# A change to a kernel

A Trainium2 kernel in Tile. Each change is traced through the code before it is run; then its result is given, and at the end why.

## The inputs

From the reference program:

~~~python
D_MODEL = 1024
BATCH = 1
SEQ = 2048
DEPTH = 1
D_INNER = D_MODEL
HEAD_DIM = 64
N_HEADS = D_INNER // HEAD_DIM
N_MIXERS = 2
GRID_W = 64
NA_ROWS = 8
NA_COLS = 16
NA_QBLOCK = 16
NA_KBLOCK = NA_QBLOCK + NA_COLS
DIL_PAIRS = ((128, 1), (512, 4), (2048, 16))
N_DIL_GROUPS = len(DIL_PAIRS)
RMS_EPS = 1e-6
NEG_INF = -1e30
kernel_name = "hybrid_natten_dilated_encoder"
_drawn_inputs = setup_inputs
def setup_inputs(seed: int = 0) -> dict:
    key = jax.random.key(seed)
    ks = jax.random.split(key, 10)
    f32 = jnp.float32
    n_in_a = 4 * D_INNER
    n_in_b = (3 * N_DIL_GROUPS + 1) * D_INNER
    return {
        "x": jax.random.normal(ks[0], (BATCH, SEQ, D_MODEL), f32),
        "norm_0": 1.0 + 0.02 * jax.random.normal(ks[1], (D_MODEL,), f32),
        "w_in_0": jax.random.normal(ks[2], (D_MODEL, n_in_a), f32) * D_MODEL ** -0.5,
        "rpb_0": 0.02 * jax.random.normal(ks[3], (N_HEADS, 2 * NA_ROWS - 1, 2 * NA_COLS - 1), f32),
        "w_out_0": jax.random.normal(ks[4], (D_INNER, D_MODEL), f32) * D_INNER ** -0.5,
        "norm_1": 1.0 + 0.02 * jax.random.normal(ks[5], (D_MODEL,), f32),
        "w_in_1": jax.random.normal(ks[6], (D_MODEL, n_in_b), f32) * D_MODEL ** -0.5,
        "w_out_1": jax.random.normal(ks[7], (D_INNER, D_MODEL), f32) * D_INNER ** -0.5,
        "norm_f": 1.0 + 0.02 * jax.random.normal(ks[8], (D_MODEL,), f32),
    }
def setup_inputs(seed=0):
    import zlib
    import numpy as np
    out = dict(_drawn_inputs(seed))
    spreads = {}
    factors = {'norm_0': 8.0, 'rpb_0': 24.106, 'norm_f': 8.985}
    for name, (base, spread) in spreads.items():
        noise = np.random.default_rng([zlib.crc32(name.encode()), seed]).standard_normal(out[name].shape)
        drawn = base * np.exp(spread * noise) if base else spread * noise
        out[name] = __import__('jax').numpy.asarray(drawn.astype(out[name].dtype))
    for name, factor in factors.items():
        out[name] = (out[name] * factor).astype(out[name].dtype)
    return out
~~~

## The kernel

This version passes the check below.

~~~python
from contextlib import ExitStack
import numpy as np
import concourse.bass as bass
import concourse.tile as tile
from concourse import mybir
from concourse._compat import with_exitstack
from concourse.masks import make_identity
F32 = mybir.dt.float32
F32R = mybir.dt.float32r
BF16 = mybir.dt.bfloat16
AF = mybir.ActivationFunctionType
OP = mybir.AluOpType
PSUM = bass.MemoryType.PSUM
DRAM = bass.MemoryType.DRAM
S, D, H, HD = 2048, 1024, 16, 64
ROWS, GW, KH, KW = 32, 64, 8, 16
NK = D // 128
NU = 4 * D // 256
NP = H // 2
RPB_ROWS, RPB_W = 26, 32
EPS = 1e-6
NEG = -1e30
KEY_ROWS = [(0, 11), (4, 19), (12, 27), (20, 32)]
KEY_COLS = [(0, 24), (8, 40), (24, 56), (40, 64)]
ROW_TYPE = [0, 1, 1, 2]
COL_TYPE = [0, 1, 1, 2]
TYPE_ROWS = [(0, 11), (-4, 11), (-4, 8)]
TYPE_COLS = [(0, 24), (-8, 24), (-8, 16)]
MASK_N = [[(u1 - u0) * (v1 - v0) for v0, v1 in TYPE_COLS] for u0, u1 in TYPE_ROWS]
MASK_ALL = sum(sum(n) for n in MASK_N)
def mask_table():
    out = []
    for t, (u0, u1) in enumerate(TYPE_ROWS):
        T = (0, 1, 3)[t]
        for c, (v0, v1) in enumerate(TYPE_COLS):
            C = (0, 1, 3)[c]
            qr = T * 8 + np.arange(8)[:, None, None, None]
            qc = C * 16 + np.arange(16)[None, :, None, None]
            kr = T * 8 + np.arange(u0, u1)[None, None, :, None]
            kc = C * 16 + np.arange(v0, v1)[None, None, None, :]
            rs = np.clip(qr - KH // 2, 0, ROWS - KH)
            cs = np.clip(qc - KW // 2, 0, GW - KW)
            ok = (kr >= rs) & (kr < rs + KH) & (kc >= cs) & (kc < cs + KW)
            out.append(np.where(ok, 0.0, NEG).astype(np.float32).reshape(128, -1))
    return np.concatenate(out, axis=1)
def blocks(T):
    r0, r1 = KEY_ROWS[T]
    out = []
    for g in range(r0 // 4, (r1 + 3) // 4):
        halves = [h for h in range(2) if abs(2 * T + h - g) <= 1]
        out.append((g, 4 * g - r0, min(4, r1 - 4 * g), halves[0] * 64, len(halves) * 64))
    return out
def rstd(nc, y, total, m, t):
    nc.vector.tensor_scalar(m, total, 1.0 / D, EPS, op0=OP.mult, op1=OP.add)
    nc.scalar.activation(t, m, AF.Sqrt)
    nc.vector.reciprocal(t, t)
    nc.vector.tensor_tensor(y, t, t, OP.mult)
    nc.vector.tensor_tensor(y, y, m, OP.mult)
    nc.vector.tensor_scalar(y, y, -0.5, 1.5, op0=OP.mult, op1=OP.add)
    nc.vector.tensor_tensor(y, y, t, OP.mult)
@with_exitstack
def build(ctx, tc, x, xt, wg, rpb, w_out, n0, nf, masks, out):
    nc = tc.nc
    ctx.enter_context(tc.manual_schedule())
    dram = ctx.enter_context(tc.tile_pool(name="dram", bufs=1, space=DRAM))
    q_hi = [dram.tile([128, S], F32, name=f"q_hi{p}") for p in range(NP)]
    q_lo = [dram.tile([128, S], F32, name=f"q_lo{p}") for p in range(NP)]
    k_hi = [dram.tile([128, S], F32, name=f"k_hi{p}") for p in range(NP)]
    k_lo = [dram.tile([128, S], F32, name=f"k_lo{p}") for p in range(NP)]
    sgd = [dram.tile([128, S], F32, name=f"sgd{p}") for p in range(NP)]
    vd = [dram.tile([2, 4, GW, 8, 128], F32, name=f"vd{u}") for u in range(4)]
    eb = dram.tile([128, H, 480], F32, name="eb")
    one = ctx.enter_context(tc.tile_pool(name="one", bufs=1))
    wide = ctx.enter_context(tc.tile_pool(name="wide", bufs=16))
    slim = ctx.enter_context(tc.tile_pool(name="slim", bufs=36))
    tiny = ctx.enter_context(tc.tile_pool(name="tiny", bufs=4))
    banks = ctx.enter_context(tc.tile_pool(name="banks", bufs=8, space=PSUM))
    def big(shape, dt, name):
        return wide.tile(shape, dt, name=name, tag="wide")
    def row(n, dt, name):
        return slim.tile([128, n], dt, name=name, tag="slim")
    def bank(n, name):
        return banks.tile([128, n], F32, name=name, tag="bank")
    ident = one.tile([128, 128], F32, name="ident")
    make_identity(nc, ident)
    ones = one.tile([128, 128], F32, name="ones")
    nc.vector.memset(ones, 1.0)
    mk = one.tile([128, MASK_ALL], BF16, name="mk")
    rt = one.tile([128, 16], F32, name="rt")
    g0 = one.tile([128, NK], F32, name="g0")
    nc.sync.dma_start(g0, n0)
    def spread_bias(r):
        for c in range(16):
            nc.sync.dma_start(eb[r * 16 + c],
                              bass.AP(tensor=rpb.tensor, offset=rpb.offset + (8 - r) * RPB_W + 7 - c + RPB_W,
                                      ap=[[RPB_ROWS * RPB_W, H], [1, 480]]))
    def load_masks():
        for o in range(0, MASK_ALL, 512):
            n = min(512, MASK_ALL - o)
            t = row(n, F32, "mraw")
            nc.sync.dma_start(t, masks[:, o:o + n])
            nc.scalar.activation(mk[:, o:o + n], t, AF.Copy)
    hh, hl = {}, {}
    rb = [None] * 4
    raws, wh, wl, acc = {}, {}, {}, {}
    lo_engine = [nc.vector]
    def load_x(k, c):
        t = row(512, F32, "xraw")
        nc.sync.dma_start(t, xt[k * 128:(k + 1) * 128, c * 512:(c + 1) * 512])
        raws["x", k, c] = t
    def load_w(u, j):
        t = row(512, F32, "wraw")
        nc.sync.dma_start(t.rearrange("p (k c) -> p k c", c=256), wg[u, :, 2 * j:2 * j + 2, :])
        raws["w", u, j] = t
    def split_w(u, j):
        if j == 0:
            wh[u] = big([128, NK, 256], F32R, "wh")
            wl[u] = big([128, NK, 256], F32R, "wl")
        t = raws.pop(("w", u, j)).rearrange("p (k c) -> p k c", c=256)
        s = slice(2 * j, 2 * j + 2)
        nc.scalar.activation(wh[u][:, s], t, AF.Copy)
        lo_engine[0].tensor_tensor(wl[u][:, s], t, wh[u][:, s].bitcast(F32), OP.subtract)
    def split_x(k, c):
        t = raws["x", k, c]
        if c == 0:
            hh[k, c] = row(512, F32R, "hh")
            hl[k, c] = row(512, F32R, "hl")
        elif k % 4 == 0:
            a, b = big([128, 4, 512], F32R, "hhw"), big([128, 4, 512], F32R, "hlw")
            for i in range(4):
                hh[k + i, c], hl[k + i, c] = a[:, i], b[:, i]
        if c and k % 2:
            nc.vector.tensor_scalar(hh[k, c], t, g0[:, k:k + 1], None, op0=OP.mult)
        else:
            nc.scalar.activation(hh[k, c], t, AF.Copy, scale=g0[:, k:k + 1])
        nc.vector.scalar_tensor_tensor(hl[k, c], t, g0[:, k:k + 1], hh[k, c].bitcast(F32),
                                       op0=OP.mult, op1=OP.subtract)
        if c:
            square(k, c)
    def square(k, c):
        t = raws.pop(("x", k, c))
        if k == 0:
            acc[c] = row(512, F32, "acc")
            nc.scalar.activation(acc[c], t, AF.Square)
        else:
            sq = row(512, F32, "sq")
            nc.scalar.activation(sq, t, AF.Square)
            nc.gpsimd.tensor_tensor(acc[c], acc[c], sq, OP.add)
    def stats(c):
        p = bank(16, "prt")
        for i in range(4):
            nc.tensor.matmul(p[:, i:i + 1], acc[c][:, i * 128:(i + 1) * 128], ones[:, :1], start=True, stop=True)
        m = tiny.tile([128, 4], F32, name="m")
        t = tiny.tile([128, 4], F32, name="t")
        rstd(nc, rt[:, 4 * c:4 * c + 4], p[:, :4], m, t)
        dg = row(512, F32, "dg")
        for i in range(4):
            nc.gpsimd.tensor_scalar(dg[:, i * 128:(i + 1) * 128], ident, rt[:, 4 * c + i:4 * c + i + 1], 1.0,
                                    op0=OP.mult, op1=OP.mult)
        return dg
    def spread_rstd(c, dg):
        p = bank(512, "prb")
        nc.tensor.matmul(p, ones, dg, start=True, stop=True)
        rb[c] = row(512, F32, "rb")
        nc.scalar.activation(rb[c], p, AF.Copy)
    def tiled(t):
        return t.rearrange("p (r C c) -> p C r c", r=8, c=16)
    def blocked(t):
        return t.rearrange("p (C r c) -> p C r c", r=8, c=16)
    def group(u, a, c):
        p = bank(512, "pp")
        cols = slice(a * 128, a * 128 + 128)
        order = (lambda t: t) if u // 4 == 1 else tiled
        for k in range(NK):
            nc.tensor.matmul(p, wh[u][:, k, cols], order(hh[k, c]), start=(k == 0), stop=False)
        for k in range(NK):
            nc.tensor.matmul(p, wh[u][:, k, cols], order(hl[k, c]), start=False, stop=False)
            nc.tensor.matmul(p, wl[u][:, k, cols], order(hh[k, c]), start=False, stop=(k == NK - 1))
        return p
    def first_groups(u):
        ps = [bank(512, "pp") for _ in range(2)]
        for k in range(NK):
            for a, p in enumerate(ps):
                w = slice(a * 128, a * 128 + 128)
                nc.tensor.matmul(p, wh[u][:, k, w], tiled(hh[k, 0]), start=(k == 0), stop=False)
                nc.tensor.matmul(p, wh[u][:, k, w], tiled(hl[k, 0]), start=False, stop=False)
                nc.tensor.matmul(p, wl[u][:, k, w], tiled(hh[k, 0]), start=False, stop=(k == NK - 1))
        return ps
    def evac(u, a, c, p):
        kind, hp = divmod(u, 4)
        hp = 2 * hp + a
        s = slice(c * 512, c * 512 + 512)
        tmp = row(512, F32, "tmp")
        if kind == 1:
            nc.vector.tensor_tensor(tmp, p, rb[c], OP.mult)
        else:
            nc.vector.tensor_tensor(blocked(tmp), blocked(p), tiled(rb[c]), OP.mult)
        if kind == 3:
            sg = row(512, F32, "sg")
            nc.scalar.activation(sg, tmp, AF.Silu)
            nc.sync.dma_start(sgd[hp][:, s], sg)
            return
        hi = row(512, F32R, "hi")
        lo = row(512, F32R, "lo")
        if kind == 0:
            nc.scalar.activation(hi, tmp, AF.Copy, scale=HD ** -0.5)
            nc.vector.scalar_tensor_tensor(lo, tmp, HD ** -0.5, hi.bitcast(F32), op0=OP.mult, op1=OP.subtract)
        else:
            nc.scalar.activation(hi, tmp, AF.Copy)
            nc.gpsimd.tensor_tensor(lo, tmp, hi.bitcast(F32), OP.subtract)
        dh, dl = (q_hi, q_lo) if kind == 0 else (k_hi, k_lo)
        nc.sync.dma_start(dh[hp][:, s], hi.bitcast(F32))
        nc.sync.dma_start(dl[hp][:, s], lo.bitcast(F32))
    def group_v(u, t):
        c, o = divmod(t, 4)
        o = slice(o * 128, o * 128 + 128)
        p = bank(256, "pv")
        for k in range(NK):
            nc.tensor.matmul(p, hh[k, c][:, o], wh[u][:, k], start=(k == 0), stop=False)
            nc.tensor.matmul(p, hh[k, c][:, o], wl[u][:, k], start=False, stop=False)
            nc.tensor.matmul(p, hl[k, c][:, o], wh[u][:, k], start=False, stop=(k == NK - 1))
        v = row(256, F32, "v")
        nc.scalar.activation(v, p, AF.Copy, scale=rt[:, t:t + 1])
        dst = vd[u - 8].rearrange("h r c g d -> g (r c) h d")[t // 2, t % 2 * 128:t % 2 * 128 + 128]
        nc.sync.dma_start(dst, v.rearrange("p (h d) -> p h d", h=2))
    KT, VT, QT, EM, SG, E = {}, {}, {}, {}, {}, {}
    og = {}
    def load_k(p):
        for s in range(2):
            t = big([128, S], F32R, f"kt{s}")
            KT[p, s] = t
            a, b = slice(s * 64, s * 64 + 64), slice(64 - s * 64, 128 - s * 64)
            nc.sync.dma_start(t[a].bitcast(F32), k_hi[p][a])
            nc.sync.dma_start(t[b].bitcast(F32), k_lo[p][a])
    def load_e(p):
        for s in range(2):
            t = row(480, F32, "e")
            E[p, s] = t.rearrange("p (u v) -> p u v", v=32)
            nc.sync.dma_start(t, eb[:, 2 * p + s])
    def load_v(p):
        VT[p] = [big([128, 2, 8, 128], F32, f"vt{i}") for i in range(2)]
        src = vd[p // 2][p % 2].rearrange("r c g d -> r c (g d)")
        for C, (c0, c1) in enumerate(KEY_COLS):
            nc.sync.dma_start(VT[p][C // 2][:4 * (c1 - c0), C % 2].rearrange("p g d -> p (g d)"), src[:, c0:c1])
    def load_q(p, T):
        s = slice(T * 512, T * 512 + 512)
        t = [row(512, F32R, n) for n in ("qa", "qb", "ql")]
        QT[p, T] = t
        for i in range(2):
            src = q_hi[p][i * 64:i * 64 + 64, s]
            nc.sync.dma_start(t[i].bitcast(F32), bass.AP(tensor=src.tensor, offset=src.offset,
                                                         ap=[[0, 2]] + [list(d) for d in src.ap]))
        nc.sync.dma_start(t[2].bitcast(F32), q_lo[p][:, s])
    def load_sg(p, T):
        SG[p, T] = row(512, F32, "sgt")
        nc.sync.dma_start(SG[p, T], sgd[p][:, T * 512:T * 512 + 512])
    todo = [[], []]
    def bias(p, ty):
        def add(s, cty):
            m0 = sum(sum(n) for n in MASK_N[:ty]) + sum(MASK_N[ty][:cty])
            (u0, u1), (v0, v1) = TYPE_ROWS[ty], TYPE_COLS[cty]
            n = MASK_N[ty][cty]
            t = row(n, F32, "em")
            EM[p, ty, cty, s] = t
            sh = lambda a: a.rearrange("p (u v) -> p u v", v=v1 - v0)
            (nc.vector if ty == 1 else nc.gpsimd).tensor_tensor(
                sh(t), E[p, s][:, u0 + 4:u1 + 4, v0 + 8:v1 + 8], sh(mk[:, m0:m0 + n]), OP.add)
        for cty in range(3):
            for s in range(2):
                todo[ty == 1].append((add, s, cty))
    def drain(*n):
        for q, m in zip(todo, n):
            for _ in range(min(m, len(q))):
                f, *a = q.pop(0)
                f(*a)
    steps = [(p, T, C) for p in range(NP) for T in range(4) for C in range(4)]
    N = len(steps)
    X, PT, O, ST = {}, {}, {}, {}
    def scores(i):
        p, T, C = steps[i]
        (r0, r1), (c0, c1) = KEY_ROWS[T], KEY_COLS[C]
        n = (r1 - r0) * (c1 - c0)
        qs = slice(C * 128, C * 128 + 128)
        pst = [bank(n, f"s{s}") for s in range(2)]
        keys = [KT[p, s].rearrange("p (r c) -> p r c", c=GW)[:, r0:r1, c0:c1] for s in range(2)]
        for s in range(2):
            nc.tensor.matmul(pst[s], QT[p, T][s][:, qs], keys[s], start=True, stop=False)
        for s in range(2):
            a = slice(s * 64, s * 64 + 64)
            nc.tensor.matmul(pst[s], QT[p, T][2][a, qs], keys[s][a], start=False, stop=True)
        ST[i] = st = tiny.tile([128, 6], F32, name="st")
        X[i] = [row(n, F32, f"x{s}") for s in range(2)]
        for s in range(2):
            nc.vector.tensor_tensor_reduce(X[i][s], pst[s], EM[p, ROW_TYPE[T], COL_TYPE[C], s], -1.0, 1e38,
                                           OP.add, OP.min, st[:, s:s + 1])
        for s in range(2):
            nc.scalar.activation(X[i][s], X[i][s], AF.Exp, bias=st[:, s:s + 1], scale=-1.0,
                                 accum_out=st[:, 2 + s:3 + s])
    def normalise(i):
        st = ST.pop(i)
        nc.vector.reciprocal(st[:, 4:6], st[:, 2:4])
        for s in range(2):
            nc.gpsimd.tensor_scalar(X[i][s], X[i][s], st[:, 4 + s:5 + s], 1.0, op0=OP.mult, op1=OP.mult)
    def transposes(i):
        p, T, C = steps[i]
        w = KEY_COLS[C][1] - KEY_COLS[C][0]
        PT[i] = {}
        xs = X.pop(i)
        bl = blocks(T)
        full = [b for b in bl if b[2] == 4]
        part = [b for b in bl if b[2] < 4]
        def turn(s, pp, o, blk):
            g, lr, nr, q0, nq = blk
            nc.tensor.transpose(pp[:nr * w, o:o + nq], xs[s][q0:q0 + nq, lr * w:(lr + nr) * w],
                                ident[q0:q0 + nq, q0:q0 + nq])
        t = [row(448 if s == 0 else 320, F32, f"ptb{s}") for s in range(2)]
        if part:
            pc = bank(128, "pc")
            for s in range(2):
                turn(s, pc, 64 * s, part[0])
                PT[i][s, part[0][0]] = (t[0], 320 + 64 * s)
        for s in range(2):
            pp = bank(320, f"pt{s}")
            o = 0
            for blk in full:
                turn(s, pp, o, blk)
                PT[i][s, blk[0]] = (t[s], o)
                o += blk[4]
            if s:
                nc.scalar.activation(t[s][:4 * w, :o], pp[:4 * w, :o], AF.Copy)
            else:
                if part:
                    k = part[0][2] * w
                    nc.scalar.activation(t[0][:k, 320:448], pc[:k], AF.Copy)
                nc.vector.tensor_copy(t[s][:4 * w, :o], pp[:4 * w, :o])
    def values(i):
        p, T, C = steps[i]
        if C == 0:
            O[p, T] = bank(512, "o")
        o = O[p, T]
        bl = sorted(blocks(T), key=lambda b: -b[4])
        w = KEY_COLS[C][1] - KEY_COLS[C][0]
        pts = PT.pop(i)
        for j, (g, lr, nr, q0, nq) in enumerate(bl):
            for s in range(2):
                t, at = pts[s, g]
                nc.tensor.matmul(o[s * 64:s * 64 + 64, C * 128 + q0:C * 128 + q0 + nq],
                                 VT[p][C // 2][:nr * w, C % 2, g, s * 64:s * 64 + 64],
                                 t[:nr * w, at:at + nq],
                                 start=(j == 0), stop=(j == len(bl) - 1), skip_group_check=True)
        if C == 3:
            if T == 0:
                og[p] = big([128, S], F32, "og")
            nc.vector.tensor_tensor(og[p][:, T * 512:T * 512 + 512], o, SG[p, T], OP.mult)
    oh, ol, wo = [], {}, {}
    def load_wo(m):
        if m < 2 * NK:
            k, j = divmod(m, 2)
            wo[m] = row(512, F32, "wo")
            nc.sync.dma_start(wo[m], w_out[k * 128:(k + 1) * 128, j * 512:j * 512 + 512])
    def split_wo(m):
        if m == 0:
            oh.extend(big([128, 2, D], F32R, "oh") for _ in range(4))
            load_wo(0)
            load_wo(1)
        load_wo(m + 2)
        k, j = divmod(m, 2)
        t = wo.pop(m)
        h = oh[k // 2][:, k % 2, j * 512:j * 512 + 512]
        nc.vector.tensor_copy(h, t)
        ol[k, j] = row(512, F32R, "ol")
        nc.gpsimd.tensor_tensor(ol[k, j], t, h.bitcast(F32), OP.subtract)
    def step(i):
        m = i - (N - 12)
        if 0 <= m < 16:
            split_wo(m)
        if i < N:
            p, T, C = steps[i]
            if C == 0:
                load_sg(p, T)
                if T + 1 < 4:
                    load_q(p, T + 1)
                elif p + 1 < NP:
                    load_q(p + 1, 0)
                if T == 1 and p + 1 < NP:
                    load_k(p + 1)
                    load_v(p + 1)
            if (T, C) in ((0, 0), (1, 1)):
                bias(p, ROW_TYPE[T + 1] if T == 0 else 2)
            elif (T, C) == (2, 1) and p + 1 < NP:
                load_e(p + 1)
            elif (T, C) == (3, 0) and p + 1 < NP:
                bias(p + 1, 0)
        if 0 <= i - 3 < N:
            transposes(i - 3)
        if i < N:
            scores(i)
        if 0 <= i - 1 < N:
            normalise(i - 1)
        drain(1, 1)
        if 0 <= i - 4 < N:
            values(i - 4)
    order = [12, 13, 14, 15, 8, 9, 10, 11]
    for i in range(4):
        order += [4 + i, i]
    items = []
    for k in range(NK):
        if k % 2 == 0:
            items.append((load_w, split_w, order[0], k // 2))
        items.append((load_x, split_x, k, 0))
    items += [(load_x, split_x, k, c) for c in range(1, 4) for k in range(NK)]
    items += [(load_w, split_w, u, j) for u in order[1:] for j in range(4)]
    AHEAD = 8
    for it in items[:AHEAD]:
        it[0](*it[2:])
    done = [0]
    def consume(n):
        for _ in range(n):
            if done[0] == len(items):
                return
            it = items[done[0]]
            it[1](*it[2:])
            done[0] += 1
            if done[0] + AHEAD - 1 < len(items):
                nx = items[done[0] + AHEAD - 1]
                nx[0](*nx[2:])
    z = row(512, BF16, "z")
    nc.gpsimd.memset(z, 0.0)
    zp = bank(512, "zp")
    for _ in range(10):
        nc.tensor.matmul(zp, z[:, :128], z, start=True, stop=True)
    consume(12)
    lo_engine[0] = nc.gpsimd
    for n, u in enumerate(order):
        if n == 1:
            load_masks()
        if 2 <= n < 10:
            spread_bias(n - 2)
        last = n + 1 == len(order)
        for c in range(4):
            if n == 0:
                if c == 0:
                    pa, pb = first_groups(u)
                    for k in range(NK):
                        square(k, 0)
                    consume(8)
                else:
                    pa = group(u, 0, c)
                    dg = stats(c - 1)
                    consume(8 if c < 3 else 4)
                    pb = group(u, 1, c)
                    spread_rstd(c - 1, dg)
                    evac(u, 0, c - 1, held[0])
                    evac(u, 1, c - 1, held[1])
                held = (pa, pb)
                continue
            consume(1)
            if n == 1 and c == 0:
                pa = group(u, 0, 0)
                dg = stats(3)
                pb = group(u, 1, 0)
                spread_rstd(3, dg)
                evac(order[0], 0, 3, held[0])
                evac(order[0], 1, 3, held[1])
                evac(u, 0, 0, pa)
                evac(u, 1, 0, pb)
                continue
            if u // 4 == 2:
                for i in range(4):
                    group_v(u, 4 * c + i)
            else:
                for a in range(2):
                    evac(u, a, c, group(u, a, c))
                    if last and c == 3 and a == 0:
                        step(1)
            if last and c == 0:
                load_e(0)
                load_q(0, 0)
                load_k(0)
                bias(0, 0)
            if last and c == 1:
                load_v(0)
                drain(6, 6)
            if last and c == 2:
                step(0)
    for i in range(2, N + 4):
        step(i)
    nfb = [row(512, F32, "nfb") for _ in range(2)]
    XR, G = {}, {}
    for j in range(2):
        nc.sync.dma_start(nfb[j], bass.AP(tensor=nf.tensor, offset=nf.offset + 512 * j, ap=[[0, 128], [1, 512]]))
    def load_res(n):
        XR[n] = [row(512, F32, "xr") for _ in range(2)]
        for j in range(2):
            nc.sync.dma_start(XR[n][j], x[n * 128:n * 128 + 128, 512 * j:512 * j + 512])
    def split_og(n):
        gh = [row(512, F32R, "gh") for _ in range(2)]
        gl = [row(512, F32R, "gl") for _ in range(2)]
        G[n] = [[a[j // 4][:, (j % 4) * 128:(j % 4) * 128 + 128] for j in range(NK)] for a in (gh, gl)]
        for k in range(NK):
            src = og[k][:, n * 128:n * 128 + 128]
            nc.scalar.activation(G[n][0][k], src, AF.Copy)
            nc.vector.tensor_tensor(G[n][1][k], src, G[n][0][k].bitcast(F32), OP.subtract)
    split_og(0)
    load_res(0)
    load_res(1)
    for n in range(16):
        if n + 2 < 16:
            load_res(n + 2)
        gh, gl = G.pop(n)
        pp = [bank(512, f"po{j}") for j in range(2)]
        for j in range(2):
            js = slice(j * 512, j * 512 + 512)
            for k in range(NK):
                nc.tensor.matmul(pp[j], gh[k], oh[k // 2][:, k % 2, js], start=(k == 0), stop=False)
                nc.tensor.matmul(pp[j], gl[k], oh[k // 2][:, k % 2, js], start=False, stop=False)
            for k in range(NK):
                nc.tensor.matmul(pp[j], gh[k], ol[k, j], start=False, stop=(k == NK - 1))
        if n + 1 < 16:
            split_og(n + 1)
        xr = XR.pop(n)
        y = [row(512, F32, "y") for _ in range(2)]
        st = tiny.tile([128, 8], F32, name="st3")
        for j in range(2):
            nc.vector.tensor_tensor(y[j], pp[j], xr[j], OP.add)
            nc.scalar.activation(xr[j], y[j], AF.Square, accum_out=st[:, j:j + 1])
        nc.vector.tensor_tensor(st[:, 2:3], st[:, 0:1], st[:, 1:2], OP.add)
        rstd(nc, st[:, 3:4], st[:, 2:3], st[:, 4:5], st[:, 5:6])
        for j in range(2):
            nc.vector.scalar_tensor_tensor(y[j], y[j], st[:, 3:4], nfb[j], op0=OP.mult, op1=OP.mult)
            nc.sync.dma_start(out[n * 128:n * 128 + 128, 512 * j:512 * j + 512], y[j])
def kernel(**inputs):
    import concourse.bacc as _bacc
    from concourse.bass_utils import run_bass_kernel_spmd as _run
    x = np.asarray(inputs["x"]).reshape(S, D)
    xp = x.reshape(4, 8, 4, 16, D).transpose(0, 2, 1, 3, 4).reshape(S, D)
    pad = np.zeros((H, RPB_ROWS, RPB_W), np.asarray(inputs["rpb_0"]).dtype)
    pad[:, 6:6 + 2 * KH - 1, :2 * KW - 1] = np.asarray(inputs["rpb_0"])
    arrays = {
        "x": np.ascontiguousarray(xp),
        "xt": np.ascontiguousarray(x.T),
        "wg": np.ascontiguousarray(np.asarray(inputs["w_in_0"]).reshape(NK, 128, NU, 256).transpose(2, 1, 0, 3)),
        "rpb": pad,
        "w_out": np.ascontiguousarray(np.asarray(inputs["w_out_0"])),
        "n0": np.ascontiguousarray(np.asarray(inputs["norm_0"]).reshape(NK, 128).T),
        "nf": np.ascontiguousarray(np.asarray(inputs["norm_f"])),
        "masks": mask_table(),
    }
    nc = _bacc.Bacc("TRN2", target_bir_lowering=False, num_devices=1)
    args = [nc.dram_tensor(f"in_{n}_dram", a.shape, mybir.dt.from_np(a.dtype), kind="ExternalInput").ap()
            for n, a in arrays.items()]
    args.append(nc.dram_tensor("out_0_dram", (S, D), F32, kind="ExternalOutput").ap())
    with tile.TileContext(nc) as tc:
        build(tc, *args)
    r = _run(nc, [{f"in_{n}_dram": a for n, a in arrays.items()}], core_ids=[0])
    y = r.results[0]["out_0_dram"].reshape(4, 4, 8, 16, D).transpose(0, 2, 1, 3, 4)
    return np.ascontiguousarray(y).reshape(1, S, D)
~~~

## The check

Each version is built for the chip and then run in the instruction-level simulator with its race detector on. The run must end, and the outputs must be finite and agree with the reference within bounds. A version can fail by a data race, a semaphore race, a deadlock, NaN or inf, wrong values, a read of memory that it has not written, or a refusal by the build. The simulator fills memory that was never written with NaN and refuses most reads of bytes that still belong to an earlier tile. Tile gives a tile its slot at its first write; tiles of one tag take their slots in the order in which the code first writes them, while other ready work may be reordered; a deadlock over slots is found when the kernel is built.

## Change 1, to the kernel above

~~~diff
--- before.py
+++ after.py
@@ -135,8 +135,6 @@
             nc.scalar.activation(hh[k, c], t, AF.Copy, scale=g0[:, k:k + 1])
         nc.vector.scalar_tensor_tensor(hl[k, c], t, g0[:, k:k + 1], hh[k, c].bitcast(F32),
                                        op0=OP.mult, op1=OP.subtract)
-        if c:
-            square(k, c)
     def square(k, c):
         t = raws.pop(("x", k, c))
         if k == 0:
@@ -367,9 +365,12 @@
         k, j = divmod(m, 2)
         t = wo.pop(m)
         h = oh[k // 2][:, k % 2, j * 512:j * 512 + 512]
-        nc.vector.tensor_copy(h, t)
+        if m % 2:
+            nc.scalar.activation(h, t, AF.Copy)
+        else:
+            nc.vector.tensor_copy(h, t)
         ol[k, j] = row(512, F32R, "ol")
-        nc.gpsimd.tensor_tensor(ol[k, j], t, h.bitcast(F32), OP.subtract)
+        (nc.vector if m % 2 else nc.gpsimd).tensor_tensor(ol[k, j], t, h.bitcast(F32), OP.subtract)
     def step(i):
         m = i - (N - 12)
         if 0 <= m < 16:
@@ -431,6 +432,10 @@
         nc.tensor.matmul(zp, z[:, :128], z, start=True, stop=True)
     consume(12)
     lo_engine[0] = nc.gpsimd
+    held = {}
+    def flush(u, c):
+        for a, p in enumerate(held.pop(c)):
+            evac(u, a, c, p)
     for n, u in enumerate(order):
         if n == 1:
             load_masks()
@@ -440,50 +445,57 @@
         for c in range(4):
             if n == 0:
                 if c == 0:
-                    pa, pb = first_groups(u)
-                    for k in range(NK):
-                        square(k, 0)
+                    held[0] = first_groups(u)
                     consume(8)
                 else:
                     pa = group(u, 0, c)
+                    if c > 1:
+                        spread_rstd(c - 2, dg)
+                        flush(u, c - 2)
+                    consume(8 if c < 3 else 4)
+                    held[c] = (pa, group(u, 1, c))
                     dg = stats(c - 1)
-                    consume(8 if c < 3 else 4)
-                    pb = group(u, 1, c)
-                    spread_rstd(c - 1, dg)
-                    evac(u, 0, c - 1, held[0])
-                    evac(u, 1, c - 1, held[1])
-                held = (pa, pb)
+                for k in range(NK):
+                    square(k, c)
                 continue
             consume(1)
-            if n == 1 and c == 0:
-                pa = group(u, 0, 0)
-                dg = stats(3)
-                pb = group(u, 1, 0)
-                spread_rstd(3, dg)
-                evac(order[0], 0, 3, held[0])
-                evac(order[0], 1, 3, held[1])
-                evac(u, 0, 0, pa)
-                evac(u, 1, 0, pb)
+            if n == 1 and c < 2:
+                pa = group(u, 0, c)
+                if c == 0:
+                    spread_rstd(2, dg)
+                    flush(order[0], 2)
+                else:
+                    dg = stats(3)
+                pb = group(u, 1, c)
+                if c == 0:
+                    held[0] = (pa, pb)
+                else:
+                    spread_rstd(3, dg)
+                    flush(order[0], 3)
+                    flush(u, 0)
+                    held[1] = (pa, pb)
+                    flush(u, 1)
                 continue
+            if last and c == 0:
+                load_e(0)
+                load_q(0, 0)
+                load_k(0)
             if u // 4 == 2:
                 for i in range(4):
                     group_v(u, 4 * c + i)
             else:
                 for a in range(2):
                     evac(u, a, c, group(u, a, c))
-                    if last and c == 3 and a == 0:
-                        step(1)
+                    if last and c >= 2:
+                        step(2 * c + a - 3)
             if last and c == 0:
-                load_e(0)
-                load_q(0, 0)
-                load_k(0)
                 bias(0, 0)
+                drain(3, 0)
             if last and c == 1:
                 load_v(0)
-                drain(6, 6)
-            if last and c == 2:
+                drain(3, 0)
                 step(0)
-    for i in range(2, N + 4):
+    for i in range(5, N + 4):
         step(i)
     nfb = [row(512, F32, "nfb") for _ in range(2)]
     XR, G = {}, {}
~~~

### Trace

1. The hunks in diff order.
 - `split_x`: drops `square(k, c)` for c > 0; touches `raws` and the "slim" tag (36 slots).
 - `split_wo`: odd m uses the scalar engine for the high part and the vector engine for the low part.
 - Before the main loop: `held = {}` and `flush`, which evacuates two PSUM banks.
 - n == 0: `consume(8)` directly follows `first_groups`; the squares of chunk c come at the end of each trip; `spread_rstd` and `flush` lag by two chunks.
 - n == 1, c < 2: the last two chunks' statistics and evacuations are spread over two trips ("bank", "tiny", "slim").
 - Last u: `load_e`, `load_q`, `load_k` move before the c == 0 group; steps 1 to 4 go inside c = 2, 3; drains become `drain(3, 0)` twice; the tail starts at 5.

2. `split_wo`. For odd m, `nc.scalar.activation(h, t, AF.Copy)` writes an SBUF F32R slice, and `nc.vector.tensor_tensor` then reads `t` and `h.bitcast(F32)`, both in SBUF. Both engines may access SBUF by the Trainium skill's SBUF page. `h` is written on scalar and read on vector; the dependence is on a tracked tile, so a wait is generated. Nothing wrong here.

3. The lifetime of raw x tiles. `load_x` does `t = row(512, F32, "xraw")` and stores it in `raws["x", k, c]`. Its last reader is the Square in `square(k, c)`. Before, for c > 0 that came inside `split_x`, and for c = 0 it came between `first_groups` and `consume(8)`. Now both are later than the next `consume(8)`. Question: do 36 slim slots still hold what is live?

4. The item list. For k = 0..7 with c = 0 there are four w items and eight x items: indices 0 to 11. Indices 12 to 19 are x(0..7, 1), 20 to 27 are x(0..7, 2), 28 to 35 are x(0..7, 3). `AHEAD = 8` loads indices 0 to 7 first. Each consumed item then loads index `done + 7`. So `consume(12)` ends with done = 12 and index 19 loaded: all of x(., 0) and all of x(., 1).

5. Slim tiles live after `consume(12)`.
 - `wraw`: four, each read only in `split_w`, so releasable.
 - `z`: read by the ten warm-up matmuls, releasable.
 - `xraw` c = 0: eight, each still owed a read by `square(k, 0)`.
 - `hh`, `hl` for c = 0: `if c == 0` uses `row(512, F32R, ...)`, so 16, read by every later projection group of chunk 0.
 - `xraw` c = 1: eight, owed reads by `split_x(k, 1)` and `square(k, 1)`.
 The sum that cannot be released is 8 + 16 + 8 = 32. Four slots remain.

6. n = 0, c = 0. `first_groups(u)` takes two PSUM banks and no slim slot. Then `consume(8)` runs.
 - First trip: `split_x(0, 1)` writes wide tiles, since `elif k % 4 == 0` takes `big`. It releases no slim tile because raw x(0, 1) still awaits its square. `load_x(0, 2)` takes slim slot 33.
 - Trips two to four: x(1, 2), x(2, 2), x(3, 2) take slots 34, 35, 36.
 - Fifth trip: `load_x(4, 2)` needs a 37th slot.
 - By the eighth trip the demand is 32 + 8 = 40.

7. Can a slot come free while x(4, 2) waits? Each holder in turn.
 - Raw x(k, 0) goes free when `square(k, 0)` runs. `square(0, 0)` does `acc[c] = row(512, F32, "acc")` and its Square writes that new slim tile. The others write a new slim `sq`.
 - In code order the first writes of `acc` and `sq` follow those of x(4..7, 2). Tiles of one tag get slots in that order, so `acc` cannot overtake x(4, 2), even if other ready work is reordered.
 - Raw x(k, 1) needs `square(k, 1)`, later still and also writing slim tiles.
 - Raw x(0..3, 2) needs `split_x(k, 2)` and its square, later.
 - `hh`, `hl` of chunk 0 need the later groups, including all of order[1:], whose weights come through slim `wraw` tiles that are behind in the same tag order.
 So x(4, 2) waits for a release that itself waits behind x(4, 2). That is a closed cycle.

8. A check of the count against the earlier version. There `square(k, 0)` preceded `consume(8)`: 32 live, plus `acc` and one or more `sq` in the four spare slots; each Square freed a raw x(., 0). After that, `acc` + 16 + 8 = 25 remained, and every `split_x(k, 1)` was followed at once by its square, freeing a raw before the next load. The peak fitted 36, which agrees with the earlier version passing, and shows that the two moves take the room away.

9. The remaining places, briefly. PSUM at n = 0, c = 2: held[0] two, held[1] two, `pa`, `prb`, then flush frees two before `pb` and `prt`; at most six of eight live. At n = 1, c = 0, held[2] and held[3] are four, with `pa` and `prb` six. `dg` is read by `spread_rstd` before each reassignment: `stats(0)` at c = 1 is spread at c = 2, `stats(1)` at c = 3, `stats(2)` at n = 1, c = 0. `flush` names match the keys in `held`.

10. Steps in the last u. c = 2 gives `step(1)`, `step(2)`; c = 3 gives `step(3)`, `step(4)`; the tail resumes at 5, so none is skipped or doubled. `bias(0, 0)` queues six adds on `todo[0]`, and two `drain(3, 0)` issue all six before `step(0)`. `bias(0, 1)` in `step(0)` fills `todo[1]`; `drain(1, 1)` in steps 0 to 3 issues four adds, while `scores(4)` needs the first two. `load_k(0)` and `load_q(0, 0)` read pair 0, stored during u = 4 and u = 0, earlier than u = 3. These indices hold.

11. Weighing. The slim cycle of steps 6 and 7 depends only on counts and first-write order, so it is met on every schedule. It arises when slots are assigned, before any simulated value exists. The forecast is a deadlock over slots of the "slim" tag, reported at build, at the fifth load of chunk 2.

Verdict before the run: it deadlocks (chance of passing: 4 in 100).

### Result

The version deadlocked.

~~~text
DeadlockException: Deadlock detected!
Tile xraw_297 (needed by I-298, InstDMACopy from kernel.py::109) is waiting for a slot of tag 'slim' of pool 'slim' (bufs=36); all of that tag's slots are held by hh_165, hh_171, hh_181, hh_187, hh_197, hh_203, hh_213, hh_219, hl_166, hl_172, hl_182, hl_188, hl_198, hl_204, hl_214, hl_220, xraw_132, xraw_134, xraw_138, xraw_140, xraw_144, xraw_163, xraw_175, xraw_179, xraw_185, xraw_191, xraw_195, xraw_201, xraw_207, xraw_211, xraw_217, xraw_223, xraw_279, xraw_283, xraw_287, xraw_291.
If the tiles on a line above must be live at the same time, raise bufs= for their tag or give some of them another tag.
  line 565, in kernel: with tile.TileContext(nc) as tc:
~~~

## Trying a fix

Steps 6 and 7 found it: `xraw_297` is the fifth chunk-2 load, and 16 `hh`/`hl` plus 20 `xraw` tiles hold all 36 slots. Squaring chunk `c` after `consume` is the fault, at c = 1 too, so every trip must square first, also before `flush`.

~~~diff
--- before.py
+++ after.py
@@ -445,4 +445,6 @@
         for c in range(4):
             if n == 0:
+                for k in range(NK):
+                    square(k, c)
                 if c == 0:
                     held[0] = first_groups(u)
@@ -456,6 +458,4 @@
                     held[c] = (pa, group(u, 1, c))
                     dg = stats(c - 1)
-                for k in range(NK):
-                    square(k, c)
                 continue
             consume(1)
~~~

Squares now free eight raws before the next eight loads. After each `consume(8)` the slim tag holds 33, 34 and 35. At c = 3 the 35 are 16 `hh`/`hl`, `rb`, `acc`, `dg`, eight raws and eight `wraw`; `acc[3]` takes slot 36 and its Square frees one for `sq`. That tightness is the main risk. PSUM peaks near eight at n = 1, c = 1, and steps 1 to 4 come inside the last projection, but their counts seem to fit. Chance of passing: 86 in 100.

The patched version passed the check.

The patched version passed, so the cycle is gone; the patch cures the fault for the check, though it was not run on a chip. "every trip must square first" is too strong: a square before each load inside `consume` also leaves room. "also before `flush`" rests on the forecast's count, which the run does not print. Given up is the late placing of the squares: each chunk's now precede its trip's groups. The other hunks passed only together.

## Why change 1 failed

The rule is the check's own: tiles of one tag are first written in code order. A raw tile is released only after its square, and that square first writes `acc` or `sq`, also of tag "slim", so a square placed behind a load cannot make room for that load. Before the change, the chunk 0 squares stood ahead of `consume(8)`, and each later `split_x` ended with its own square ahead of the next load.

On a chip. The build stops while the instructions are being ordered, so no program exists and nothing reaches a chip.

The trace in hindsight. The forecast of the trace was right. Steps 5 to 7 decided it, with 32 slots pinned, four spare and a block on the fifth load. The result also bears out that the four `wraw` tiles and `z` hold no slot at the stop, and that `acc` and `sq` did not overtake the load. Steps 9 and 10 lie beyond the point where the build stopped, so the failing run shows nothing of them; the lines they treat stand in the patched version, which passed. Step 9 leaves out the n = 1, c = 1 trip.

To carry over. When a tile's last read is moved later past a loop that loads tiles of the same tag, count the slots pinned before each load, and check whether the freeing instruction must itself first write a tile of that tag behind that load.
